# A change to a kernel

A Trainium2 kernel in raw Bass. Each change is traced through the code before it is run; then its result is given, and at the end why.

## The inputs

From the reference program:

~~~python
D_MODEL = 1024
BATCH = 1
SEQ = 512
DEPTH = 2
N_MEM = 256
XA_HEADS = 4
XA_HD = D_MODEL // XA_HEADS
W_A = D_MODEL
H_A = 8
HD_A = W_A // H_A
CONV_A = 4
C_RG = 8.0
W_B = D_MODEL // 2
POOL_WINDOWS = (2, 4, 8, 16)
G_B = len(POOL_WINDOWS)
HD_B = W_B // G_B
IN_AB = 2 * W_A + W_B
OUT_AB = W_A + W_B
CONV_C = 31
D_FF = 3 * D_MODEL
CONV_F = 3
EPS = 1e-6
N_EVEN = (DEPTH + 1) // 2
N_ODD = DEPTH // 2
DEPTH_2 = 1
GRID_W = 64
HEAD_DIM = 64
RWKV_HEADS = 8
RWKV_WIDTH = RWKV_HEADS * HEAD_DIM
DECAY_RANK = 64
ICLR_RANK = 64
GATE_RANK = 128
NA_HEADS = 8
NA_WIDTH = NA_HEADS * HEAD_DIM
NA_MAX_WIN_ROWS = 8
NA_WIN_COLS = 16
N_GROUPS = 4
EXPERTS_PER_GROUP = 8
N_EXPERTS = N_GROUPS * EXPERTS_PER_GROUP
D_EXPERT = 256
TOP_K_IN_GROUP = 2
RMS_EPS = 1e-6
GN_EPS = 64e-5
NEG_INF = -1e30
RWKV_COLS = 3 * RWKV_WIDTH + 2 * DECAY_RANK + 2 * ICLR_RANK + GATE_RANK
NA_COLS = 3 * NA_WIDTH
GATE_COLS = 2 * D_MODEL
IN_COLS = RWKV_COLS + NA_COLS + GATE_COLS
def setup_inputs(seed=0):
    out = dict(first_inputs(seed))
    for name, value in second_inputs(seed + 1).items():
        if name != "x":
            out[name + "_2"] = value
    return out
def setup_inputs(seed=0):
    import zlib
    import numpy as np
    out = dict(_drawn_inputs(seed))
    spreads = {}
    factors = {'a_gate_x_b': 4.694,
     'a_gate_a_b': 8.0,
     'c_b_pw1': 3.386,
     'c_ln_b': 3.149,
     'xa_norm': 4.07,
     'xa_mem_norm': 2.908,
     'lnx_g_2': 2.937,
     'lnx_b_2': 6.447,
     'q_gain_2': 8.0,
     'k_gain_2': 8.0,
     'rpb_2': 7.654,
     'b_gate_2': 8.0,
     'b_router_group_2': 46.943,
     'b_router_expert_2': 3.135}
    for name, (base, spread) in spreads.items():
        noise = np.random.default_rng([zlib.crc32(name.encode()), seed]).standard_normal(out[name].shape)
        drawn = base * np.exp(spread * noise) if base else spread * noise
        out[name] = __import__('jax').numpy.asarray(drawn.astype(out[name].dtype))
    for name, factor in factors.items():
        out[name] = (out[name] * factor).astype(out[name].dtype)
    return out
~~~

## The kernel

This version passes the check below. Parts that the changes do not touch are left out, as marked.

~~~python
from contextlib import ExitStack
import numpy as np
import concourse.bass as bass
from concourse import mybir
F32 = mybir.dt.float32
F32R = mybir.dt.float32r
U8 = mybir.dt.uint8
U32 = mybir.dt.uint32
ALU = mybir.AluOpType
ACT = mybir.ActivationFunctionType
AX_X = mybir.AxisListType.X
P = 128
D = 1024
S = 512
# ... lines 15 to 26 left out
HEAD = 64
# ... lines 28 to 32 left out
CHUNK = 64
# ... lines 34 to 36 left out
LEVELS = 6
# ... lines 38 to 57 left out
    at, n = {}, 0
    for key, _, _ in _vector_names():
        at[key] = n
# ... lines 61 to 63 left out
        at[key] = n
        n += taps * width // P
    for key in ("q_gain", "k_gain"):
        at[key] = n
        n += 1
    return at, n
def _plan():
    plan = [("ab_in", h) for h in range(8)] + [("pool_in", i) for i in range(2)]
    plan += [("ab_out_a", i) for i in range(4)] + [("ab_out_b", i) for i in range(2)]
    for l in range(DEPTH):
# ... lines 74 to 77 left out
        for p in range(3):
            plan += [(f"up{l}", 8 * p + i) for i in range(8)] + [(f"down{l}", 4 * p + i) for i in range(4)]
# ... lines 80 to 85 left out
def _consts():
    p = np.arange(P)
    c = {"ident": np.eye(P), "head_ones": (p[:, None] // HEAD == p[None, :] // HEAD)}
    t = np.arange(16)
    for g, w in enumerate(POOL_WINDOWS):
        c[f"pool{g}"] = np.broadcast_to(1.0 / np.minimum(t + 1, w), (P, 16))
    col = np.arange(GRID_W)
# ... lines 93 to 96 left out
    c["gn_eps"] = np.full((P, 1), GN_EPS)
    c["kk_eps"] = np.full((P, 1), 1e-12)
    c["ones"] = np.ones((P, P))
    c["seg8"] = np.broadcast_to((np.arange(32) % 8 != 0), (P, 32))
    c["seg4"] = np.broadcast_to((np.arange(16) % 4 != 0), (P, 16))
# ... lines 102 to 112 stand in the diff
    p = np.arange(P)
    c = {"before": p[:, None] < p[None, :], "one32": np.ones((P, 32)),
         "block": np.broadcast_to(np.arange(SPARE), (P, SPARE)),
         "expert": np.broadcast_to(np.arange(N_EXPERTS), (P, N_EXPERTS)),
         "above": np.broadcast_to(N_EXPERTS - 1.0 - np.arange(N_EXPERTS), (P, N_EXPERTS)),
         "row": p[:, None] + P * np.arange(3)[None, :],
# ... lines 119 to 130 stand in the diff
    for k, v in arrays.items():
        at[k] = (n, v.shape[1])
        n += v.shape[1]
    return at, n
class Line:
    counting = True
    def __init__(self, sem, step=1):
        self.sem, self.step, self.count, self.value = sem, step, 0, {}
    def mark(self, *event):
        self.count += self.step
        assert self.value.get(event, self.count) == self.count, event
        self.value[event] = self.count
        return self.sem, self.step
    def at(self, *event):
        return self.sem, (self.value.get(event, self.step) if Line.counting else self.value[event])
    def now(self):
        return self.sem, self.count
class Counting:
    def matmul(self, *args, **kw):
        return self
    transpose = activation = tensor_tensor = scalar_tensor_tensor = tensor_scalar = tensor_copy = matmul
    tensor_reduce = tensor_tensor_scan = copy_predicated = reciprocal = memset = matmul
    dma_start = indirect_dma_start = matmul
    def then_inc(self, *args):
        return self
    def wait_ge(self, *args):
        return self
def build(nc, stream, vectors, consts, rconsts, x_in, mem_in, gates_w, group_w, lora_w,
# ... lines 159 to 161 left out
    def line(name, step=1):
        lines.append(Line(stack.enter_context(nc.semaphore(name)), step))
# ... lines 164 to 166 left out
    def sb(ctx, name, shape, dt=F32):
        return ctx.enter_context(nc.sbuf_tensor(name, shape, dt))
# ... lines 169 to 177 left out
    bank = [stack.enter_context(nc.psum_tensor(f"bank{i}", [P, S], F32)) for i in range(8)]
    def const(name):
        a, n = c_at[name]
        return cst[:, a:a + n]
# ... lines 182 to 238 left out
        p_shift = sb(ph, "p_shift", [P, 2, S])
        p_mu0 = sb(ph, "p_mu0", [P, 15])
        p_rcol = sb(ph, "p_rstd_col", [P, 4])
        p_gain8 = sb(ph, "p_gain8", [P, 1])
    first_half.close()
# ... lines 244 to 250 stand in the diff
        rw_kk = sb(ph, "rw_kk", [P, S])
        rw_ksum = sb(ph, "rw_ksum", [P, 2, S])
        rw_tokV = sb(ph, "rw_tok_V", [P, 4, P])
        rw_tail = sb(ph, "rw_tail", [P, 2, S])
        rw = []
# ... lines 256 to 263 stand in the diff
        na_v = sb(ph, "na_v", [P, 4, RW])
        na_qk = sb(ph, "na_qk", [P, 2, S])
        na_bias = sb(ph, "na_bias", [P, 14, GRID_W])
        na_score = sb(ph, "na_score", [P, 4, S])
        na_pT = sb(ph, "na_pT", [P, 4, S])
# ... lines 269 to 318 left out
    pool_rw = [line(f"pool_rwkv{d}") for d in range(2)]
# ... lines 320 to 341 left out
    def take_bank(T, name, freed_by, *event):
        b = bank_turn[0] % 7
        assert bank_of.get(name, b) == b, name
        bank_turn[0] += 1
        if bank_freed[b]:
            T.wait_ge(*bank_freed[b][0].at(*bank_freed[b][1]))
        bank_freed[b] = (freed_by, event)
        bank_of[name] = b
        return bank[b]
    def held(*name):
        return bank[bank_of[name]]
# ... lines 353 to 364 left out
    def act_take(A, n):
        for m in new_splits(n):
# ... lines 367 to 369 left out
            A.activation(ring(m)["hi"][m % SLOTS][:, :], ring(m)["raw"][m % RAW][:, :],
                         ACT.Copy).then_inc(*w_hi.mark(m))
# ... lines 372 to 376 left out
    def matmul(T, out_ap, lhsT, rhs, first=True, last=True):
        return T.matmul(out_ap, lhsT, rhs, start=first, stop=last, skip_group_check=True)
# ... lines 379 to 382 left out
    def project(T, n, cols, c, acts, tiles, b, done, event, ready=None, width=S):
# ... lines 384 to 393 left out
        return V.scalar_tensor_tensor(out=out_ap, in0=in0, scalar=scalar, in1=in1, op0=op0, op1=op1)
    def ts(V, out_ap, a, s1, s2, op0, op1=None):
# ... lines 396 to 401 left out
    def act_norm_tile(A, i, j, x_ready, xg_free=None, square_free=None):
# ... lines 403 to 419 left out
    def pe_norm_sum(T, i, j, bank7_free=None):
# ... lines 421 to 423 left out
        matmul(T, bank[7][:, :], const("ones"), square[:, j % 2, :], j == 0, j == KT - 1).then_inc(
            *pe_norm.mark(i, "sum", j))
    def act_norm_root(A, i):
        A.wait_ge(*pe_norm.at(i, "sum", KT - 1))
        A.activation(root[:, :], bank[7][:, :], ACT.Sqrt, scale=1.0 / D, bias=const("eps")).then_inc(
# ... lines 429 to 434 left out
    def pe_out(T, units, cols, acts, tiles, done, tag, i=None, ready=None):
# ... lines 436 to 452 left out
    def dve_out(V, units, cols, done, added, tag, i=None, bias=None):
# ... lines 454 to 498 left out
        for half, (mine, ahead) in enumerate(ab_heads_of):
# ... lines 500 to 516 left out
        for half, (mine, ahead) in enumerate(ab_heads_of):
# ... lines 518 to 541 left out
    def act_mixer(A):
        A.wait_ge(*dve_ab.at("s"))
        A.activation(decay_e, decay_s, ACT.Exp, scale=-1.0).then_inc(*act_ab.mark("decay_exp"))
        for half, (mine, ahead) in enumerate(ab_heads_of):
# ... lines 546 to 581 left out
            for h4, h in enumerate(mine):
                A.wait_ge(*dve_ab.at("ya", h))
                A.activation(ab_y_hi[:, h, :], ab_gate[:, h4, :], ACT.Copy).then_inc(*act_ab.mark("y_hi", h))
        for n in units_of("ab_out_a", 4):
            act_take(A, n)
        for g in range(4):
            A.wait_ge(*pe_ab.at("xa", KT - 1))
            A.wait_ge(*dve_ab.at("grouped", g))
            A.activation(ab_y_hi[:, g, :], ab_ga[:, g, :], ACT.Copy).then_inc(*act_ab.mark("yb_hi", g))
# ... lines 591 to 623 left out
        for half, (mine, ahead) in enumerate(ab_heads_of):
# ... lines 625 to 716 left out
    def pe_xa_stage(T, l):
# ... lines 718 to 733 left out
        for u in range(4):
# ... lines 735 to 737 left out
            for t in range(2):
                b = take_bank(T, (l, "v", u, t), dve_xa, l, "v", u, t)
                rows = slice(t * P, (t + 1) * P)
# ... lines 741 to 904 left out
    def act_ffn(A, l):
        m, i = ffn[l], f_norm_before(l)
        A.wait_ge(*normed(i))
        for p in range(3):
            for j in range(KT):
# ... lines 910 to 920 left out
                A.activation(m["hi"][p % 2][:, j, :], m["u"][:, s, :], ACT.Copy).then_inc(*act_f.mark(l, "hi", ch))
# ... lines 922 to 961 left out
    def pe_conformer(T):
# ... lines 963 to 984 left out
        for j in range(KT):
            T.wait_ge(*act_c.at("square", j))
            matmul(T, b[:, :], const("ones"), square[:, j % 2, :], j == 0, j == KT - 1).then_inc(*pe_c.mark("var", j))
        pe_out(T, units_of("pw2", 4), 2 * P, (c_s_hi, c_s_lo), range(KT), pe_c, ("x",), 4,
               ready=lambda k: dve_c.at("s_lo", k))
    def act_conformer(A):
        A.wait_ge(*normed(3))
        n_diag = 0
        for j in range(KT):
# ... lines 994 to 1001 left out
            for k in c_order:
                if n_diag >= 4:
                    A.wait_ge(*pe_c.at("conv", n_diag - 4))
                A.activation(c_diag[:, n_diag % 4, :], const("ident"), ACT.Copy, scale=c_tap(j)(k)).then_inc(
# ... lines 1006 to 1008 left out
        A.activation(c_mu[:, :], held("c_mean")[:, :], ACT.Copy, scale=1.0 / D).then_inc(*act_c.mark("mean"))
# ... lines 1010 to 1015 left out
        A.activation(c_mu[:, :], held("c_var")[:, :], ACT.Sqrt, scale=1.0 / D, bias=const("eps")).then_inc(
            *act_c.mark("root"))
        for j in range(KT):
# ... lines 1019 to 1021 left out
            A.activation(c_s_hi[:, j, :], c_h[:, j, :], ACT.Copy).then_inc(*act_c.mark("s_hi", j))
# ... lines 1023 to 1114 left out
    def pe_second(T):
# ... lines 1116 to 1124 left out
        for u in range(2):
# ... lines 1126 to 1128 left out
            for t in range(4):
                rows = slice(t * P, (t + 1) * P)
# ... lines 1131 to 1136 left out
        for t in range(4):
            for c in range(2):
# ... lines 1139 to 1142 left out
                matmul(T, b[:, :], const("head_ones"), square[:, c, :]).then_inc(*pe_p.mark("qk_sum", t, c))
# ... lines 1144 to 1149 left out
    def act_second(A):
        A.wait_ge(*x_spilled.at("x"))
        for s, (name, u, c, mu) in enumerate(p_shifts):
# ... lines 1153 to 1157 left out
            A.activation(shift_target(s), p_shift[:, s % 2, :], ACT.Copy, scale=p_mu0[:, mu:mu + 1]).then_inc(
# ... lines 1159 to 1165 left out
        for t in range(4):
            act_take(A, place[("na_qk", t)])
            for c in range(2):
# ... lines 1169 to 1173 left out
                A.activation(root[:, :], held("qk_sum", t, c)[:, :], ACT.Sqrt, scale=1.0 / HEAD,
                             bias=const("eps")).then_inc(*act_p.mark("qk_root", t, c))
# ... lines 1176 to 1182 left out
    def dve_second(V):
# ... lines 1184 to 1188 left out
        ts(V, p_gain8[:, :], vcol("q_gain"), HEAD ** -0.5, None, ALU.mult).then_inc(*dve_p.mark("gain8"))
# ... lines 1190 to 1246 left out
                advance(dirs)
                advance(others)
            others.append(tail(t))
        while others:
            advance(others)
# ... lines 1252 to 1266 stand in the diff
    up_low = [(1, 0), (0, 1)]
    chunk_order = [list(range(8)), list(range(8))[::-1]]
    def rkv_of(t):
        return [rw_rkv[:, t % 2, m, :] for m in range(3)]
    def wait_second(E):
# ... lines 1272 to 1278 left out
    def sp_mixers(Y):
        wait_second(Y)
        Y.dma_start(rw_c[:, :], rconsts).then_inc(*rw_const_load.mark("constants"))
        Y.dma_start(rw_masks_f32, level_masks.rearrange("p m c -> p (m c)")).then_inc(*rw_const_load.mark("masks"))
        Y.dma_start(rw_up[:, :, :], lora_w).then_inc(*rw_const_load.mark("up"))
# ... lines 1284 to 1287 left out
        def tail(t):
            for step in range(TAIL_STEPS):
                if step == 4 and t + 2 < 4:
# ... lines 1291 to 1295 left out
        def attention():
            Y.dma_start(na_v[:, :, :], p_spill[36:40].rearrange("t p c -> p t c")).then_inc(*na_v_load.mark("v"))
            for t in range(4):
# ... lines 1299 to 1302 left out
                for par in range(2):
# ... lines 1304 to 1306 left out
                    for a in range(2):
                        Y.dma_start(na_bias[a * HEAD:(a + 1) * HEAD, :, :],
                                    bias_na[h, 1 - a:15 - a, :, :].rearrange("m q k -> q m k")).then_inc(
                            *na_bias_load[a].mark(h))
                    for step in range(6):
# ... lines 1312 to 1315 left out
    def pe_mixers(T):
        wait_second(T)
        T.wait_ge(*rw_const_load.at("up"))
        def quarter(t):
            T.wait_ge(*act_kk.at("square", t))
            b = take_bank(T, ("kk", t), act_kk, "root", t)
            matmul(T, b[:, :], const("head_ones"), rw_temps[0][0]).then_inc(*pe_kk.mark("sum", t))
            b = take_bank(T, ("tokV", t), act_kk, "tokV", t)
            T.wait_ge(*rkv_load[t % 2][2].at(t))
            for i in range(4):
                mm = T.transpose(b[:, i * P:(i + 1) * P], rkv_of(t)[2][:, i * P:(i + 1) * P], const("ident"))
            mm.then_inc(*pe_kk.mark("tokV", t))
            return [direction(t, d) for d in range(2)]
        def direction(t, d):
            done, by_act, by_dve = pe_rw[d], act_rw[d], dve_rw[d]
            one = rw[d]
            R, A_, B, K, Bh, Kh = [one[m][:, :] for m in ("R", "A", "B", "K", "Bh", "Kh")]
            rows, cols = slice(d * HEAD, (d + 1) * HEAD), slice(t * P, (t + 1) * P)
            b = take_bank(T, ("lw", t, d), by_act, "lw", t)
            matmul(T, b[:, :], rw_up[rows, 0, cols], wl[rows, :]).then_inc(*done.mark("lw", t))
            b = take_bank(T, ("a", t, d), by_act, "a", t)
            matmul(T, b[:, :], rw_up[rows, 1, cols], al[rows, :]).then_inc(*done.mark("a", t))
            yield
            yield
            b = take_bank(T, ("At", t, d), by_act, "At", t, 1)
            T.wait_ge(*by_dve.at("A", t))
            for i in range(4):
# ... lines 1343 to 1355 stand in the diff
            yield
            products("KA", K, A_, by_dve, "lak")
# ... lines 1358 to 1379 stand in the diff
                if l == 2:
                    products("KR", K, R, by_dve, "Lrk")
                if l == 3 or l == 4:
                    name, src = (("tokB", Bh), ("tokK", Kh))[l - 3]
                    b = take_bank(T, (name, t, d), by_act, name, t)
                    T.wait_ge(*pool_rw[d].at(name, t))
# ... lines 1386 to 1409 stand in the diff
            b_eo = [take_bank(T, ("MN", t, d, e), by_dve, "N", t, e) for e in range(2)]
            UW, tokB, tokK = one["UW"], one["tokB"], one["tokK"]
            for par in range(2):
                hc = slice(par * HEAD, (par + 1) * HEAD)
                for c in range(8):
                    i, rows, b = c // 2, slice((c % 2) * HEAD, (c % 2 + 1) * HEAD), b_eo[c % 2]
                    o, o2 = slice(i * HEAD, (i + 1) * HEAD), slice((4 + i) * HEAD, (5 + i) * HEAD)
                    matmul(T, b[hc, o], UW[rows, par, i, HEAD:P], tokB[rows, i, hc])
# ... lines 1418 to 1441 stand in the diff
                b = take_bank(T, ("S", t, d, step), by_dve, "S", t, step)
                c = order[step]
                T.wait_ge(*by_dve.at("S", t, step - 1))
                for par in range(2):
                    hc = slice(par * HEAD, (par + 1) * HEAD)
                    mm = matmul(T, b[hc, 0:HEAD], one["MT"][hc, c, :], one["S"][hc, c, :])
# ... lines 1448 to 1456 stand in the diff
        def tail(t):
            yield
            b = take_bank(T, ("tail_sum", t), dve_tail, "centred", t)
            T.wait_ge(*act_tail.at("y", t))
            matmul(T, b[:, :], const("head_ones"), rw_tail[:, 0, :]).then_inc(*pe_tail.mark("sum", t))
# ... lines 1462 to 1464 left out
            matmul(T, b[:, :], const("head_ones"), rw_tail[:, 1, :]).then_inc(*pe_tail.mark("var", t))
# ... lines 1466 to 1469 left out
            matmul(T, b[:, :], const("head_ones"), rw_ksum[:, t % 2, :]).then_inc(*pe_tail.mark("bonus", t))
# ... lines 1471 to 1473 left out
        def attention():
            for h in range(8):
                t, hc = h // 2, slice((h % 2) * HEAD, (h % 2 + 1) * HEAD)
                yield
                for qt in range(4):
# ... lines 1479 to 1482 left out
                    matmul(T, b[:, :], na_qk[hc, 0, qt * P:(qt + 1) * P], na_qk[hc, 1, :]).then_inc(
# ... lines 1484 to 1487 left out
                for k in range(4):
                    b = take_bank(T, ("na_t", h, k), act_na, "pT", h, k)
                    for qt in range(4):
                        if k == 0:
                            T.wait_ge(*dve_na.at("p", h, qt))
                        mm = T.transpose(b[:, qt * P:(qt + 1) * P], na_score[:, qt, k * P:(k + 1) * P], const("ident"))
# ... lines 1494 to 1500 left out
                for k in range(4):
                    T.wait_ge(*act_na.at("pT", h, k))
                    mm = matmul(T, b[hc, :], na_v[:, k, h * HEAD:(h + 1) * HEAD], na_pT[:, k, :], k == 0, k == 3)
                mm.then_inc(*pe_na.mark("out", h))
        side_by_side(quarter, tail, attention)
    def act_mixers(A):
        wait_second(A)
        A.wait_ge(*rw_const_load.at("up"))
        A.wait_ge(*dve_kk.at("masks"))
        def quarter(t):
            if t:
                for d in range(2):
                    A.wait_ge(*pe_rw[d].at("y", t - 1))
                    A.wait_ge(*pool_rw[d].at("MT", t - 1))
# ... lines 1515 to 1518 left out
            A.activation(rw_temps[0][2], held("kk", t)[:, :], ACT.Sqrt, scale=1.0, bias=const("kk_eps")).then_inc(
                *act_kk.mark("root", t))
            A.wait_ge(*pe_kk.at("tokV", t))
            A.activation(rw_tokV[:, :, :], quad(held("tokV", t)), ACT.Copy).then_inc(*act_kk.mark("tokV", t))
            return [direction(t, d) for d in range(2)]
        def direction(t, d):
            done, by_pe, by_dve = act_rw[d], pe_rw[d], dve_rw[d]
# ... lines 1526 to 1529 left out
            A.wait_ge(*by_pe.at("lw", t))
            A.wait_ge(*dve_kk.at("kk", t))
            A.activation(t0, held("lw", t, d)[:, :], ACT.Sigmoid, bias=vcol(w0, t)).then_inc(*done.mark("lw", t))
            A.wait_ge(*by_pe.at("a", t))
            A.activation(t1, held("a", t, d)[:, :], ACT.Sigmoid, bias=vcol(a0, t)).then_inc(*done.mark("a", t))
            yield
            A.wait_ge(*by_dve.at("cumulative", t))
            A.wait_ge(*by_dve.at("rest", t))
            A.activation(one["DC"][:, :], by_chunk(t2)[:, :, CHUNK - 1], ACT.Exp).then_inc(*done.mark("DC", t))
            A.activation(one["R"][:, :], dR, ACT.Exp).then_inc(*done.mark("R", t))
            A.activation(one["A"][:, :], dA, ACT.Exp).then_inc(*done.mark("A", t))
            A.activation(one["B"][:, :], dR, ACT.Exp, scale=-1.0).then_inc(*done.mark("B", t))
            A.wait_ge(*by_dve.at("B", t))
            A.activation(dH, dH, ACT.Exp).then_inc(*done.mark("H", t))
            yield
            A.wait_ge(*by_pe.at("At", t))
# ... lines 1546 to 1565 stand in the diff
                    A.wait_ge(*by_pe.at(name, t))
                    A.activation(one[name][:, :, :], quad(held(name, t, d)), ACT.Copy).then_inc(*done.mark(name, t))
                yield
            for par in range(2):
                A.wait_ge(*by_pe.at("UW", t, par))
                A.activation(one["UW"][:, par, :, :], quad(held("UW", t, d, par)), ACT.Copy).then_inc(
                    *done.mark("UW", t, par))
            yield
            for step in range(8):
                yield
        def tail(t):
# ... lines 1577 to 1579 left out
            A.activation(rw_tail[:, 0, :], bank[7][:, :], ACT.Copy).then_inc(*act_tail.mark("y", t))
# ... lines 1581 to 1585 left out
            A.activation(rw_tail[:, 1, :], held("tail_var", t)[:, :], ACT.Sqrt, scale=1.0 / HEAD,
                         bias=const("gn_eps")).then_inc(*act_tail.mark("root", t))
            for step in range(TAIL_STEPS - 2):
                yield
        def attention():
            for h in range(8):
                hc = slice((h % 2) * HEAD, (h % 2 + 1) * HEAD)
# ... lines 1593 to 1603 left out
                for k in range(4):
                    A.wait_ge(*pe_na.at("t", h, k))
                    A.activation(na_pT[:, k, :], held("na_t", h, k)[:, :], ACT.Copy).then_inc(
# ... lines 1607 to 1613 left out
                A.activation(na_out[hc, :], held("na_o", h)[hc, :], ACT.Copy).then_inc(*act_na.mark("out", h))
        side_by_side(quarter, tail, attention)
    def dve_mixers(V):
        wait_second(V)
        V.wait_ge(*rw_const_load.at("up"))
        V.tensor_copy(rw_masks[:, :, :].rearrange("p m c -> p (m c)"), rw_masks_f32).then_inc(*dve_kk.mark("masks"))
# ... lines 1620 to 1622 left out
        def quarter(t):
            if t:
                for d in range(2):
                    V.wait_ge(*pe_rw[d].at("y", t - 1))
                    V.wait_ge(*pool_rw[d].at("MT", t - 1))
# ... lines 1628 to 1634 left out
        def direction(t, d):
            done, by_pe, by_act = dve_rw[d], pe_rw[d], act_rw[d]
# ... lines 1637 to 1639 left out
            R, A_, B, K, Bh, Kh = [one[m][:, :] for m in ("R", "A", "B", "K", "Bh", "Kh")]
            MT, N_, St = one["MT"], one["N"], one["S"]
            t0, t1, t2, t3 = rw_temps[d]
            up, low = up_low[d]
# ... lines 1644 to 1646 left out
            V.wait_ge(*by_act.at("a", t))
# ... lines 1648 to 1654 left out
            V.tensor_tensor_scan(t2, rconst("reset"), t0, 0.0, ALU.mult, ALU.add).then_inc(*done.mark("cumulative", t))
            V.wait_ge(*done.now())
            V.tensor_tensor(t3, t2, t0, ALU.subtract).then_inc(*done.mark("before", t))
            total = by_chunk(t2)[:, :, CHUNK - 1:CHUNK].to_broadcast([P, 8, CHUNK])
# ... lines 1659 to 1664 left out
            V.wait_ge(*by_act.at("R", t))
            V.tensor_tensor(R, R, r_, ALU.mult).then_inc(*done.mark("R", t))
            V.wait_ge(*by_act.at("A", t))
            stt(V, A_, A_, -1.0, kk, ALU.mult, ALU.mult).then_inc(*done.mark("A", t))
            V.wait_ge(*by_act.at("B", t))
# ... lines 1670 to 1706 stand in the diff
            V.wait_ge(*pool_rw[d].at("MT", t))
            for e in range(2):
                mn = held("MN", t, d, e)[:, :].rearrange("p (m c j) -> p m c j", m=2, c=4)
                V.tensor_tensor(even_odd(MT[:, :, :])[:, e], even_odd(MT[:, :, :])[:, e], mn[:, 0], ALU.add).then_inc(
# ... lines 1711 to 1717 stand in the diff
                yield
                c, c_next = order[step], order[step + 1]
                V.wait_ge(*by_pe.at("S", t, step))
                if step == 0:
                    V.wait_ge(*done.at("N", t, 1))
                V.tensor_tensor(St[:, c_next, :], held("S", t, d, step)[:, 0:HEAD], N_[:, c, :], ALU.add).then_inc(
                    *done.mark("S", t, step))
            yield
        def tail(t):
# ... lines 1727 to 1730 left out
            stt(V, yt, held("tail_sum", t)[:, :], -1.0 / HEAD, yt, ALU.mult, ALU.add).then_inc(
# ... lines 1732 to 1740 left out
            V.wait_ge(*pool_rw[1].at("ksum", t))
# ... lines 1742 to 1751 left out
        def attention():
            for h in range(8):
                yield
                for qt in range(4):
                    st = na_stat[:, qt, :]
                    rows = na_bias[:, 6 - 2 * qt:14 - 2 * qt, :].rearrange("p m k -> p (m k)")
# ... lines 1758 to 1761 left out
                    V.tensor_tensor(na_score[:, qt, :], held("na_s", h, qt)[:, :], rows, ALU.add).then_inc(
# ... lines 1763 to 1779 left out
    def pool_mixers(G):
        wait_second(G)
        G.wait_ge(*rw_const_load.at("up"))
        def quarter(t):
            return [direction(t, d) for d in range(2)]
        def direction(t, d):
            done, by_act, by_dve = pool_rw[d], act_rw[d], dve_rw[d]
# ... lines 1787 to 1790 left out
            G.wait_ge(*by_dve.at("kd", t))
# ... lines 1792 to 1797 left out
            else:
                G.wait_ge(*pool_rw[0].at("ksum", t))
                G.tensor_tensor(ksum, ksum, Kh, ALU.add).then_inc(*done.mark("ksum", t))
            G.wait_ge(*by_act.at("H", t))
            G.wait_ge(*done.now())
# ... lines 1803 to 1810 stand in the diff
                *done.mark("MT", t))
            for step in range(DIR_STEPS - 1):
                yield
        def tail(t):
            for step in range(TAIL_STEPS):
                yield
        def attention():
            for h in range(8):
                for a in range(2):
                    G.wait_ge(*na_bias_load[a].at(h))
                G.tensor_tensor(na_bias[:, :, :], na_bias[:, :, :],
                                const("na_mask").unsqueeze(1).to_broadcast([P, 14, GRID_W]), ALU.add).then_inc(
                    *pool_na.mark("bias", h))
                for step in range(6):
# ... lines 1825 to 1867 left out
    def act_combine(A):
        wait_mixers(A)
        for side, name in enumerate(("o_rwkv", "o_na")):
# ... lines 1871 to 1873 left out
            for k in range(4):
                A.activation(mix_y_hi[:, k, :], mix_y[:, side, k, :], ACT.Copy).then_inc(*act_mix.mark("y_hi", side, k))
            for half in range(2):
                act_take(A, place[(name, half)])
                if side:
                    for j in range(4 * half, 4 * half + 4):
                        A.wait_ge(*dve_mix.at("sum", j))
                        A.activation(mix_z_hi[:, j, :], mix_gate[:, j % 4, :], ACT.Copy).then_inc(
# ... lines 1882 to 1964 left out
        row = (3 * e + u) * P
# ... lines 1966 to 1971 left out
    def sp_experts(Y):
# ... lines 1973 to 1981 left out
        for t in range(4):
            Y.dma_start(h_rows[t * P:(t + 1) * P, :], row_of(t, slice(0, D))).then_inc(*h_store.mark(t))
# ... lines 1984 to 2001 left out
    def pe_rows_of_tile(T, j):
# ... lines 2003 to 2006 left out
        mm.then_inc(*pe_e.mark("rows", j))
    def pe_turn_rows(T, k):
        T.wait_ge(*row_load[k % ROWS_AHEAD].at(k))
        for half in range(2):
# ... lines 2011 to 2019 left out
        for half, m in enumerate(gate_at(k)):
# ... lines 2021 to 2040 left out
        for half in range(2):
# ... lines 2042 to 2090 left out
    def act_rows_of_tile(A, j):
        i = j % 2
        A.wait_ge(*(pe_e.at("rows", j - 2) if j >= 2 else pe_e.at("logits")))
        A.activation(square[:, i, :], x[:, j, :], ACT.Identity, scale=vcol("norm2_g", j)).then_inc(*act_e.mark("h", j))
        A.wait_ge(*pe_e.at("rows", j))
# ... lines 2096 to 2099 left out
    def act_use(A, m):
        for n in unit_splits(m):
# ... lines 2102 to 2107 left out
            A.activation(e_hi_of(n)[:, :], e_raws[n % RAWS], ACT.Copy).then_inc(*e_hi.mark(n))
    def act_turn_rows(A, k):
        for half in range(2):
# ... lines 2111 to 2113 left out
            A.activation(e_h_hi[:, k % 2, 4 * half:4 * half + 4, :],
                         held("turn", k, half)[:, :].rearrange("p (k c) -> p k c", k=4), ACT.Copy).then_inc(
                *act_e.mark("h_hi", k, half))
    def act_experts(A):
# ... lines 2118 to 2128 left out
        for k in range(BLOCKS + 1):
# ... lines 2130 to 2139 left out
            if k >= 1:
# ... lines 2141 to 2144 left out
                A.activation(e_y_row[:, (k - 1) % 2, 0:S], held("down", k - 1, 0)[:, :], ACT.Copy).then_inc(
                    *act_e.mark("y", k - 1))
            if k < BLOCKS:
                A.wait_ge(*pe_e.at("turn_he", k))
                A.activation(e_he_hi[:, k % 2, :, :],
                             held("turn_he", k)[:, 0:2 * P].rearrange("p (k c) -> p k c", k=2), ACT.Copy).then_inc(
# ... lines 2151 to 2157 left out
    def dve_first_of(V, name, dst, values, top, n, seg, tmp_ap):
# ... lines 2159 to 2161 left out
        V.tensor_tensor_scan(flat(tmp_ap), const(seg), flat(dst), 0.0, ALU.mult, ALU.add).then_inc(
# ... lines 2163 to 2217 left out
        for c, one in enumerate((r_one1, r_one2)):
# ... lines 2219 to 2222 left out
        V.tensor_tensor(r_both, r_choice[0], r_choice[1], ALU.add).then_inc(*dve_e.mark("both"))
# ... lines 2224 to 2261 left out
        V.tensor_tensor(sq3, econst("block").unsqueeze(2).to_broadcast([P, SPARE, 32]),
                        r_ended.unsqueeze(1).to_broadcast([P, SPARE, 32]), ALU.is_ge).then_inc(*dve_e.mark("owners"))
# ... lines 2264 to 2269 left out
            V.tensor_tensor(e_w_index[:, :, u], r_owner, econst("row")[:, u:u + 1].to_broadcast([P, SPARE]),
                            ALU.add).then_inc(*dve_e.mark("w_index", u))
# ... lines 2272 to 2277 left out
        for half in range(2):
# ... lines 2279 to 2320 left out
    def pool_gather(G, dst, src, index, limit=None):
# ... lines 2322 to 2324 left out
        return G.indirect_dma_start(dst, None, src, at_rows, bounds_check=limit, oob_is_err=False)
# ... lines 2326 to 2423 left out
        for one in lines:
# ... lines 2425 to 2436 left out
def _unit_arrays(inp):
# ... lines 2438 to 2451 left out
    for l in range(DEPTH):
        for m in "kvqo":
            w[f"w{m}{l}"] = pack(inp[f"xa_w{m}"][l], 2 * P)
        up = inp["f_w_up"][l]
# ... lines 2456 to 2475 left out
    return np.stack([w[name][i] for name, i in _plan()])
# ... lines 2477 to 2480 left out
    return np.concatenate([gate_up, down], axis=1).reshape(-1, UNIT)
# ... lines 2482 to 2533 left out
~~~

## The check

Each version is built for the chip and then run in the instruction-level simulator with its race detector on. The run must end, and the outputs must be finite and agree with the reference within bounds. A version can fail by a data race, a semaphore race, a deadlock, NaN or inf, wrong values, a read of memory that it has not written, or a refusal by the build. The simulator fills memory that was never written with NaN and refuses most reads of bytes that still belong to an earlier tile. The race detector takes semaphore waits and drains, with what follows from them, as order. Queue order serves between TensorE's matmuls and transposes, except in the row-tile case below; on another engine it does not order a compute instruction's write after an earlier compute instruction's read, whatever the distance. It also counts as data races, when nothing orders them, two engines on one PSUM bank and 32-partition quadrant, reads included; two matmuls from different row tiles of one tiling mode into one bank and quadrant; and two Pool instructions in which different Q7 cores both read or both write the same 16 partitions, the cores being counted from each operand's start partition. A wait on an engine's compute instruction covers its earlier compute instructions. Most reads of SBUF or PSUM bytes last written under another tensor's name are refused, padding included.

## Change 1, to the kernel above

~~~diff
--- before.py
+++ after.py
@@ -102,11 +102,10 @@
     return {k: np.ascontiguousarray(v, np.float32) for k, v in c.items()}
 def _rwkv_consts():
     p = np.arange(P)
-    t, s = p[:, None], p[None, :]
-    same = t // CHUNK == s // CHUNK
-    c = {"ident2": (t % HEAD == np.arange(HEAD)[None, :])}
-    c["strict0"], c["incl0"] = same & (t > s), same & (t >= s)
-    c["strict1"], c["incl1"] = same & (t < s), same & (t <= s)
+    t, s = p[:, None] % CHUNK, np.arange(CHUNK)[None, :]
+    c = {"ident2": t == s}
+    c["strict0"], c["incl0"] = t > s, t >= s
+    c["strict1"], c["incl1"] = t < s, t <= s
     c["reset"] = np.broadcast_to(np.arange(S) % CHUNK != 0, (P, S))
     return {k: np.ascontiguousarray(v, np.float32) for k, v in c.items()}
 def _expert_consts():
@@ -119,12 +118,12 @@
          "token": p[:, None] + P * np.arange(4)[None, :]}
     return {k: np.ascontiguousarray(v, np.float32) for k, v in c.items()}
 def _level_masks():
-    t, s = np.arange(P)[:, None], np.arange(P)[None, :]
+    t, s = np.arange(P)[:, None] % CHUNK, np.arange(CHUNK)[None, :]
     masks = []
     for l in range(LEVELS):
         half = 1 << l
         block = (t // (2 * half) == s // (2 * half)) & (t // half > s // half)
-        masks += [block, block.T]
+        masks += [block, (t // (2 * half) == s // (2 * half)) & (t // half < s // half)]
     return np.ascontiguousarray(np.stack(masks, axis=1).astype(np.float32))
 def _places(arrays):
     at, n = {}, 0
@@ -244,7 +243,7 @@
     with ExitStack() as ph:
         rc_at, n_rc = _places(_rwkv_consts())
         rw_c = sb(ph, "rw_constants", [P, n_rc])
-        rw_masks = sb(ph, "rw_level_masks", [P, 2 * LEVELS, P], U8)
+        rw_masks = sb(ph, "rw_level_masks", [P, 2 * LEVELS, HEAD], U8)
         rw_up = sb(ph, "rw_lora_w", [P, 3, RW])
         rw_omka = sb(ph, "rw_omka", [P, 4])
         rw_rkv = sb(ph, "rw_rkv", [P, 2, 3, S])
@@ -256,8 +255,8 @@
         for d in range(2):
             one = {m: sb(ph, f"rw_{m}{d}", [P, S]) for m in ("R", "A", "B", "K", "Bh", "Kh")}
             one.update({f"tok{m}": sb(ph, f"rw_tok{m}{d}", [P, 4, P]) for m in "BK"})
-            one.update({m: sb(ph, f"rw_{m}{d}", [P, 2, 4, P]) for m in
-                        ("GA", "UW", "LT", "X", "XT", "U", "Lrb", "Lrk")})
+            one.update({m: sb(ph, f"rw_{m}{d}", [P, 2, 4, P]) for m in ("GA", "UW")})
+            one.update({m: sb(ph, f"rw_{m}{d}", [P, 8, HEAD]) for m in ("LT", "X", "XT", "U", "Lrb", "Lrk")})
             one.update({m: sb(ph, f"rw_{m}{d}", [P, 8, HEAD]) for m in ("MT", "N", "S")})
             one["DC"] = sb(ph, f"rw_DC{d}", [P, 8])
             rw.append(one)
@@ -1252,15 +1251,23 @@
     def rconst(name):
         a, n = rc_at[name]
         return rw_c[:, a:a + n]
-    def four(ap):
-        return ap.unsqueeze(1).to_broadcast([P, 4, P])
+    def block_at(par, e, i):
+        return 4 * (par ^ e) + i
+    def half_rows(e):
+        return slice(e * CHUNK, (e + 1) * CHUNK)
+    def repeated(ap, n):
+        return ap.unsqueeze(1).to_broadcast([P, n, HEAD])
+    def blocks(b, n):
+        return b[:, 0:n * HEAD].rearrange("p (n c) -> p n c", c=HEAD)
+    def fours(q):
+        return slice(4 * q, 4 * q + 4)
     def quad(b):
         return b[:, :].rearrange("p (t c) -> p t c", t=4)
     def by_chunk(ap):
         return ap.rearrange("p (c t) -> p c t", t=CHUNK)
     def even_odd(ap):
         return ap.rearrange("p (i e) j -> p e i j", e=2)
-    rw_masks_f32 = x[:, 3:6, :].rearrange("p a b -> p (a b)")
+    rw_masks_f32 = x[:, 3:5, :].rearrange("p a b -> p (a b)")[:, 0:2 * LEVELS * HEAD]
     rw_temps = [[x[:, 3, :], x[:, 4, :], x[:, 5, :], x[:, 6, :]],
                 [x[:, 7, :], square[:, 0, :], square[:, 1, :], root[:, :]]]
     wl, al, gl = x[:, 0, :], x[:, 1, :], x[:, 2, :]
@@ -1343,13 +1350,19 @@
                 mm = T.transpose(b[:, i * P:(i + 1) * P], A_[:, i * P:(i + 1) * P], const("ident"))
             mm.then_inc(*done.mark("At", t))
             def products(name, lhs, rhs, freed_by, freed):
-                for par in range(2):
-                    b = take_bank(T, (name, t, d, par), freed_by, freed, t, par)
-                    rows = slice(par * HEAD, (par + 1) * HEAD)
+                for q in range(2):
+                    b = take_bank(T, (name, t, d, q), freed_by, freed, t, q)
                     for i in range(4):
-                        c = slice(i * P, (i + 1) * P)
-                        mm = matmul(T, b[:, c], lhs[rows, c], rhs[rows, c])
-                    mm.then_inc(*done.mark(name, t, par))
+                        for e in range(2):
+                            rows, c = half_rows(q ^ e), half_rows(2 * i + e)
+                            mm = matmul(T, b[half_rows(e), i * HEAD:(i + 1) * HEAD], lhs[rows, c], rhs[rows, c])
+                    mm.then_inc(*done.mark(name, t, q))
+            def block_products(b, lhs, rhs):
+                for n in range(8):
+                    for e in range(2):
+                        mm = matmul(T, b[half_rows(e), n * HEAD:(n + 1) * HEAD], one[lhs][half_rows(e), n, :],
+                                    one[rhs][half_rows(e), n, :])
+                return mm
             T.wait_ge(*by_dve.at("B", t))
             products("AB", A_, B, by_dve, "X0")
             products("BA", B, A_, by_act, "LT")
@@ -1358,22 +1371,22 @@
             yield
             b = take_bank(T, ("G", t, d), by_act, "G", t)
             T.wait_ge(*act_kk.at("tokV", t))
+            for q in range(2):
+                T.wait_ge(*by_dve.at("lak", t, q))
             for par in range(2):
-                T.wait_ge(*by_dve.at("lak", t, par))
                 for i in range(4):
-                    mm = matmul(T, b[:, (4 * par + i) * HEAD:(4 * par + i + 1) * HEAD], one["U"][:, par, i, :],
-                                rw_tokV[:, i, par * HEAD:(par + 1) * HEAD])
+                    for e in range(2):
+                        mm = matmul(T, b[half_rows(e), (4 * par + i) * HEAD:(4 * par + i + 1) * HEAD],
+                                    one["U"][half_rows(e), block_at(par, e, i), :],
+                                    rw_tokV[half_rows(e), i, par * HEAD:(par + 1) * HEAD])
             mm.then_inc(*done.mark("G", t))
             for l in range(1, LEVELS):
-                for par in range(2):
-                    b = take_bank(T, ("U", t, d, l, par), by_act, "U", t, l, par)
-                    if l == 1:
-                        T.wait_ge(*by_act.at("LT", t, par))
-                    else:
-                        T.wait_ge(*by_dve.at("XT", t, l - 1, par))
-                    for i in range(4):
-                        mm = matmul(T, b[:, i * P:(i + 1) * P], one["LT"][:, par, i, :], one["X"][:, par, i, :])
-                    mm.then_inc(*done.mark("U", t, l, par))
+                b = take_bank(T, ("U", t, d, l), by_act, "U", t, l)
+                if l == 1:
+                    T.wait_ge(*by_act.at("LT", t, 1))
+                else:
+                    T.wait_ge(*by_dve.at("XT", t, l - 1))
+                block_products(b, "LT", "X").then_inc(*done.mark("U", t, l))
                 yield
                 if l == 1:
                     products("BR", B, R, by_dve, "Lrb")
@@ -1386,24 +1399,21 @@
                     for i in range(4):
                         mm = T.transpose(b[:, i * P:(i + 1) * P], src[:, i * P:(i + 1) * P], const("ident"))
                     mm.then_inc(*done.mark(name, t))
-                for par in range(2):
-                    T.wait_ge(*by_act.at("U", t, l, par))
-                    if l < LEVELS - 1:
-                        b = take_bank(T, ("X", t, d, l, par), by_dve, "X", t, l, par)
-                        for i in range(4):
-                            mm = matmul(T, b[:, i * P:(i + 1) * P], one["XT"][:, par, i, :], one["U"][:, par, i, :])
-                        mm.then_inc(*done.mark("X", t, l, par))
-                    b = take_bank(T, ("XT", t, d, l, par), by_dve, "XT", t, l, par)
-                    for i in range(4):
-                        mm = matmul(T, b[:, i * P:(i + 1) * P], one["U"][:, par, i, :], one["XT"][:, par, i, :])
-                    mm.then_inc(*done.mark("XT", t, l, par))
+                T.wait_ge(*by_act.at("U", t, l))
+                if l < LEVELS - 1:
+                    b = take_bank(T, ("X", t, d, l), by_dve, "X", t, l)
+                    block_products(b, "XT", "U").then_inc(*done.mark("X", t, l))
+                b = take_bank(T, ("XT", t, d, l), by_dve, "XT", t, l)
+                block_products(b, "U", "XT").then_inc(*done.mark("XT", t, l))
                 yield
+            T.wait_ge(*by_dve.at("XT", t, LEVELS - 1))
+            T.wait_ge(*by_act.at("G", t))
             for par in range(2):
                 b = take_bank(T, ("UW", t, d, par), by_act, "UW", t, par)
-                T.wait_ge(*by_dve.at("XT", t, LEVELS - 1, par))
-                T.wait_ge(*by_act.at("G", t))
                 for i in range(4):
-                    mm = matmul(T, b[:, i * P:(i + 1) * P], one["XT"][:, par, i, :], one["GA"][:, par, i, :])
+                    for e in range(2):
+                        mm = matmul(T, b[half_rows(e), i * P:(i + 1) * P], one["XT"][half_rows(e), block_at(par, e, i), :],
+                                    one["GA"][half_rows(e), par, i, :])
                 mm.then_inc(*done.mark("UW", t, par))
             yield
             T.wait_ge(*by_act.at("UW", t, 1))
@@ -1418,24 +1428,29 @@
                     matmul(T, b[hc, o2], tokB[rows, i, hc], UW[rows, par, i, 0:HEAD], True, False)
                     mm = matmul(T, b[hc, o2], tokK[rows, i, hc], rw_tokV[rows, i, hc], False, True)
             mm.then_inc(*done.mark("MN", t))
-            b = take_bank(T, ("Z", t, d), by_dve, "Z", t)
-            for par in range(2):
-                T.wait_ge(*by_dve.at("Lrb", t, par))
-                for i in range(4):
-                    mm = matmul(T, b[par * HEAD:(par + 1) * HEAD, i * P:(i + 1) * P], UW[:, par, i, HEAD:P],
-                                one["Lrb"][:, par, i, :])
-            mm.then_inc(*done.mark("Z", t))
             opened = d == 1
             if not opened:
                 T.wait_ge(*(act_tail.at("y", t - 1) if t else act_norm.at(7, "root")))
-            for par in range(2):
-                hc = slice(par * HEAD, (par + 1) * HEAD)
-                T.wait_ge(*by_dve.at("Lrk", t, par))
+            def y_within(q):
+                T.wait_ge(*by_dve.at("Lrk", t, q))
                 for i in range(4):
-                    o = slice(i * P, (i + 1) * P)
-                    matmul(T, bank[7][hc, o], UW[:, par, i, 0:HEAD], one["Lrb"][:, par, i, :],
-                           not opened and i == 0, False)
-                    matmul(T, bank[7][hc, o], rw_tokV[:, i, hc], one["Lrk"][:, par, i, :], False, False)
+                    for e in range(2):
+                        par, n = q ^ e, 4 * q + i
+                        hc, o = half_rows(par), half_rows(2 * i + e)
+                        matmul(T, bank[7][hc, o], UW[half_rows(e), par, i, 0:HEAD], one["Lrb"][half_rows(e), n, :],
+                               not opened and q == 0 and i == 0, False)
+                        matmul(T, bank[7][hc, o], rw_tokV[half_rows(e), i, hc], one["Lrk"][half_rows(e), n, :],
+                               False, False)
+            y_within(0)
+            b_z = [take_bank(T, ("Z", t, d, e), by_dve, "Z", t, e) for e in range(2)]
+            for q in range(2):
+                for i in range(4):
+                    for e in range(2):
+                        par, n = q ^ e, 4 * q + i
+                        mm = matmul(T, b_z[e][half_rows(par), i * HEAD:(i + 1) * HEAD], UW[half_rows(e), par, i, HEAD:P],
+                                    one["Lrb"][half_rows(e), n, :])
+            mm.then_inc(*done.mark("Z", t))
+            y_within(1)
             order = chunk_order[d]
             for step in range(7):
                 yield
@@ -1448,9 +1463,9 @@
                 mm.then_inc(*done.mark("S", t, step))
             yield
             T.wait_ge(*by_dve.at("S", t, 6))
-            for par in range(2):
-                hc = slice(par * HEAD, (par + 1) * HEAD)
-                for c in range(8):
+            for c in range(8):
+                for par in range(2):
+                    hc = slice(par * HEAD, (par + 1) * HEAD)
                     o = slice(c * CHUNK, (c + 1) * CHUNK)
                     mm = matmul(T, bank[7][hc, o], one["S"][hc, c, :], R[hc, o], False, d == 1 and c == 7)
             mm.then_inc(*done.mark("y", t))
@@ -1546,20 +1561,18 @@
             for par in range(2):
                 A.activation(one["GA"][:, par, :, HEAD:P], quad(held("At", t, d))[:, :, par * HEAD:(par + 1) * HEAD],
                              ACT.Copy).then_inc(*done.mark("At", t, par))
-            for par in range(2):
-                A.wait_ge(*by_dve.at("XT", t, 0, par))
-                A.activation(one["LT"][:, par, :, :], quad(held("BA", t, d, par)), ACT.Copy).then_inc(
-                    *done.mark("LT", t, par))
+            for q in range(2):
+                A.wait_ge(*by_dve.at("XT0", t, q))
+                A.activation(one["LT"][:, fours(q), :], blocks(held("BA", t, d, q), 4), ACT.Copy).then_inc(
+                    *done.mark("LT", t, q))
             yield
             yield
             A.wait_ge(*by_pe.at("G", t))
             A.activation(one["GA"][:, :, :, 0:HEAD], held("G", t, d)[:, :].rearrange("p (a t c) -> p a t c", a=2, t=4),
                          ACT.Copy).then_inc(*done.mark("G", t))
             for l in range(1, LEVELS):
-                for par in range(2):
-                    A.wait_ge(*by_pe.at("U", t, l, par))
-                    A.activation(one["U"][:, par, :, :], quad(held("U", t, d, l, par)), ACT.Copy).then_inc(
-                        *done.mark("U", t, l, par))
+                A.wait_ge(*by_pe.at("U", t, l))
+                A.activation(one["U"][:, :, :], blocks(held("U", t, d, l), 8), ACT.Copy).then_inc(*done.mark("U", t, l))
                 yield
                 if l == 3 or l == 4:
                     name = ("tokB", "tokK")[l - 3]
@@ -1670,37 +1683,36 @@
             V.tensor_tensor(K, B, Kh, ALU.mult).then_inc(*done.mark("K", t))
             V.tensor_tensor(B, B, Bh, ALU.mult).then_inc(*done.mark("B", t))
             yield
-            for par in range(2):
-                V.wait_ge(*by_pe.at("AB", t, par))
-                V.wait_ge(*pool_rw[d].at("XT", t, 1))
-                V.copy_predicated(one["X"][:, par, :, :], four(rw_masks[:, low, :]),
-                                  quad(held("AB", t, d, par))).then_inc(*done.mark("X0", t, par))
-            for par in range(2):
-                V.wait_ge(*by_pe.at("BA", t, par))
-                V.copy_predicated(one["XT"][:, par, :, :], four(rw_masks[:, up, :]),
-                                  quad(held("BA", t, d, par))).then_inc(*done.mark("XT", t, 0, par))
-            yield
-            for par in range(2):
-                V.wait_ge(*by_pe.at("KA", t, par))
-                V.tensor_tensor(one["U"][:, par, :, :], quad(held("KA", t, d, par)), four(rconst(f"strict{up}")),
-                                ALU.mult).then_inc(*done.mark("lak", t, par))
+            for q in range(2):
+                V.wait_ge(*by_pe.at("AB", t, q))
+                V.wait_ge(*pool_rw[d].at("XT", t))
+                V.copy_predicated(one["X"][:, fours(q), :], repeated(rw_masks[:, low, :], 4),
+                                  blocks(held("AB", t, d, q), 4)).then_inc(*done.mark("X0", t, q))
+            for q in range(2):
+                V.wait_ge(*by_pe.at("BA", t, q))
+                V.copy_predicated(one["XT"][:, fours(q), :], repeated(rw_masks[:, up, :], 4),
+                                  blocks(held("BA", t, d, q), 4)).then_inc(*done.mark("XT0", t, q))
+            yield
+            for q in range(2):
+                V.wait_ge(*by_pe.at("KA", t, q))
+                V.tensor_tensor(one["U"][:, fours(q), :], blocks(held("KA", t, d, q), 4),
+                                repeated(rconst(f"strict{up}"), 4), ALU.mult).then_inc(*done.mark("lak", t, q))
             yield
             for l in range(1, LEVELS):
                 yield
                 if l == 1 or l == 2:
                     name, product = (("Lrb", "BR"), ("Lrk", "KR"))[l - 1]
-                    for par in range(2):
-                        V.wait_ge(*by_pe.at(product, t, par))
-                        V.tensor_tensor(one[name][:, par, :, :], quad(held(product, t, d, par)),
-                                        four(rconst(f"incl{up}")), ALU.mult).then_inc(*done.mark(name, t, par))
-                for par in range(2):
-                    if l < LEVELS - 1:
-                        V.wait_ge(*by_pe.at("X", t, l, par))
-                        V.copy_predicated(one["X"][:, par, :, :], four(rw_masks[:, 2 * l + low, :]),
-                                          quad(held("X", t, d, l, par))).then_inc(*done.mark("X", t, l, par))
-                    V.wait_ge(*by_pe.at("XT", t, l, par))
-                    V.copy_predicated(one["XT"][:, par, :, :], four(rw_masks[:, 2 * l + up, :]),
-                                      quad(held("XT", t, d, l, par))).then_inc(*done.mark("XT", t, l, par))
+                    for q in range(2):
+                        V.wait_ge(*by_pe.at(product, t, q))
+                        V.tensor_tensor(one[name][:, fours(q), :], blocks(held(product, t, d, q), 4),
+                                        repeated(rconst(f"incl{up}"), 4), ALU.mult).then_inc(*done.mark(name, t, q))
+                if l < LEVELS - 1:
+                    V.wait_ge(*by_pe.at("X", t, l))
+                    V.copy_predicated(one["X"][:, :, :], repeated(rw_masks[:, 2 * l + low, :], 8),
+                                      blocks(held("X", t, d, l), 8)).then_inc(*done.mark("X", t, l))
+                V.wait_ge(*by_pe.at("XT", t, l))
+                V.copy_predicated(one["XT"][:, :, :], repeated(rw_masks[:, 2 * l + up, :], 8),
+                                  blocks(held("XT", t, d, l), 8)).then_inc(*done.mark("XT", t, l))
                 yield
             yield
             V.wait_ge(*by_pe.at("MN", t))
@@ -1711,7 +1723,9 @@
                     *done.mark("MT", t, e))
                 V.tensor_copy(even_odd(N_[:, :, :])[:, e], mn[:, 1]).then_inc(*done.mark("N", t, e))
             V.wait_ge(*by_pe.at("Z", t))
-            V.tensor_tensor(R, R, held("Z", t, d)[:, :], ALU.add).then_inc(*done.mark("Z", t))
+            for e in range(2):
+                chunks = R.rearrange("p (i e c) -> p e i c", e=2, c=CHUNK)[:, e]
+                V.tensor_tensor(chunks, chunks, blocks(held("Z", t, d, e), 4), ALU.add).then_inc(*done.mark("Z", t, e))
             order = chunk_order[d]
             V.memset(St[:, order[0], :], 0.0).then_inc(*done.mark("S", t, -1))
             for step in range(7):
@@ -1803,8 +1817,7 @@
             G.tensor_tensor(Kh, Kh, dH, ALU.mult).then_inc(*done.mark("tokK", t))
             G.tensor_tensor(Bh, Bh, dH, ALU.mult).then_inc(*done.mark("tokB", t))
             for m in ("X", "XT"):
-                for par in range(2):
-                    G.tensor_copy(one[m][:, par, :, :], four(const("ident"))).then_inc(*done.mark(m, t, par))
+                G.tensor_copy(one[m][:, :, :], repeated(rconst("ident2"), 8)).then_inc(*done.mark(m, t))
             G.wait_ge(*by_act.at("DC", t))
             G.tensor_tensor(one["MT"][:, :, :], rconst("ident2").unsqueeze(1).to_broadcast([P, 8, HEAD]),
                             one["DC"][:, :].unsqueeze(2).to_broadcast([P, 8, HEAD]), ALU.mult).then_inc(
~~~

### Trace

1. The hunks, in the diff's order.
- `_rwkv_consts`, `_level_masks`: constants shrink from [P,128] to [P,64] per item; masks become [P,12,64].
- Buffers: `rw_masks` [P,12,64] U8; `LT, X, XT, U, Lrb, Lrk` go from [P,2,4,128] to [P,8,64].
- Helpers: `block_at`, `half_rows`, `repeated`, `blocks`, `fours`; `rw_masks_f32` becomes 768 columns of `x[:, 3:5]`.
- PE: `products` and `block_products` use 64-row operands; `G`, the levels, `UW`, `Z` and the bank 7 sums are rewritten; `Z` takes two banks; the final `y` loop swaps its nesting.
- ACT: `LT` waits on `XT0`; one `U` copy per level.
- DVE: events `X0`, `XT0`, `X`, `XT`, `Lrb`, `Lrk`; `Z` is added in two halves.
- Pool: one `X` and one `XT` initialisation each.

2. Constants. `t = p % 64`, `s = 0..63`, so `ident2` is 1 at p%64 = s, and `strict`/`incl` are the within-chunk triangles. The second level mask is the transpose condition inside 64 columns. The mask staging needs 2·6·64 = 768 floats; `x[:, 3:5, :]` holds 1024. The copy target is 12·64 = 768 columns, so the sizes agree. The declaration of the DRAM input is left out. SBUF use falls.

3. Does the block layout match between producer and readers? In `products`, bank q, output half e, column block i takes head q^e and chunk 2i+e. DVE stores it at block n = 4q+i. A reader wanting head par at half e needs q = par^e, which is `block_at` = 4·(par^e)+i. For par=1, e=0, i=2 that is block 6: q=1, head 1, chunk 4. `rw_tokV[half_rows(e), i, ...]` holds chunk 2i+e on the same partitions. The values agree in `G`, `UW` and, with `par = q ^ e`, in `y_within`.

4. Are operand partitions legal? Each changed matmul takes both operands from the same half, starting at 0 or 64, and writes 64 partitions starting at 0 or 64. The widest block product ends at column 8·64 = 512 fp32, exactly one bank.

5. Row tiles in one PSUM quadrant. The Trainium skill's PSUM page says different row tiles cannot access one bank at once and software must synchronise them.
- `products`: in bank q, half e always comes from row half q^e. q=0 gives 0→0, 1→1; q=1 gives 1→0, 0→1, in another bank. One row tile per quadrant per bank.
- `block_products`, `G`, `UW`: row half e writes output half e.
- `Z`: `b_z[e]` receives only row half e, whichever `par` it writes.
These hold within each use. Reuse of such a bank goes through the reader named in `take_bank`.

6. Level dependences. At l=1 PE waits for `LT(t,1)`; ACT waited for `XT0(t,1)` first, and DVE issued both `X0` before that. The l=1 `U` copy waits for PE `U(t,1)`, issued after `G` read the old `U`. At l=3, PE waits for DVE `XT(t,2)`, which follows `X(t,2)`. DVE overwrites `XT` only after PE `XT(t,l)`, which covers the earlier `X` product reading it. At l=5 no `X` is produced or awaited. The merged waits cover every merged buffer.

7. Initialisation. Pool writes all 8 blocks of `X`, then `XT`. DVE waits for pool `("XT", t)`, the later of the two. The partial predicated writes therefore meet initialised bytes. `ident2` comes under the constants load already awaited through `up`.

8. Does removal of the `Lrb` wait before `Z` matter? `y_within(0)` waits for `Lrk(t,0)`. DVE marks both `Lrb` at l=1 on the same line and `Lrk` at l=2, so the larger count includes them. R is split as `(i e c)`; `[:, e]` selects chunks e, 2+e, 4+e, 6+e, as in `b_z[e]`.

9. Can the extra `Z` bank deadlock? Per direction this stretch takes two `MN` banks and two `Z` banks. With both directions that is 8 takes over 7 banks. If nothing else intervenes, the eighth waits for `N(t,0)` of the first direction, which DVE reaches from an already issued `MN` and pool `MT`. No cycle appears. The neighbouring attention takes are partly left out.

10. Bank 7, run by hand. Old code used all 128 rows for the within-chunk sums, hence a single row tile. The new code has `par, n = q ^ e, 4 * q + i` and `hc = half_rows(par)`, with operands at `half_rows(e)`.
- q=0, i=0, e=0: rows 0-63 write partitions 0-63, columns 0-63. e=1: rows 64-127 write partitions 64-127.
- q=0, i=3, e=0: rows 0-63 write partitions 0-63, columns 384-447.
- q=1, i=0, e=0: rows 0-63 write partitions 64-127. e=1: rows 64-127 write partitions 0-63, columns 64-127.
So bank 7, quadrants 0 and 1, get matmuls from row tile 0 in `y_within(0)` and row tile 1 in `y_within(1)`, both in the 64-row, 64-column mode. The mirrored case holds for quadrants 2 and 3.

11. Is anything ordering these two calls? `y_within(0)` carries no `then_inc`. Between it and `y_within(1)` come `take_bank` for the two `Z` banks, 16 `Z` matmuls and `T.wait_ge(*by_dve.at("Lrk", t, 1))`. The last waits on DVE work from level 2, fed by `KR`, issued long before. The `take_bank` waits are for releases of banks filled by earlier takes, and no reader waits for `y_within(0)`. The first increment after it is `Z`, and PE waits for nothing derived from that before `y_within(1)`. The `Z` matmuls are only queue order, which does not serve across row tiles. There is no `yield` in between. The suspicion stands.

12. Start flags. With `not opened and q == 0 and i == 0`, each half of bank 7 is cleared once, by its own e. Later columns find clear bits and overwrite, then the `tokV` product adds. The accumulation itself is right if ordered.

13. Final `y`. Row half par writes output half par. The wait on DVE `S(t,6)` passes through PE `S` marks issued after `y_within(1)`, so that change of row tile is ordered. Across directions, d=0's `y_within(1)` and d=1's `y_within(0)` also change row tiles in bank 7; no printed wait in d=1 depends on the former, a second instance of the same fault.

14. Weighing: layouts, masks, merged waits and bank rotation hold on the printed lines. The failure met first should be the unordered pair of row tiles writing bank 7 at t=0, d=0. It depends on no data and recurs each quarter. The forecast is a data race; the doubt is whether the separating `Z` matmuls are accepted as order.

Verdict before the run: it fails with a data race (chance of passing: 23 in 100).

### Result

The version failed with a data race.

~~~text
PsumBankConflict: PSUM bank conflict (core 0): PE WRITE(bank7) and the earlier PE WRITE(bank7) both use PSUM bank 7, partitions 64-95, and nothing orders them: the earlier instruction is PE instruction #8681 and engine PE is only synchronized with PE instructions through #8607. PSUM collision: two Tensor Engine matmuls from different row tiles (stationary operands at SBUF partitions 64 and 0, tiling mode 64x64) write the same PSUM bank quadrant (partitions 64-127 and 64-127) without ordering. The PE array runs different row tiles of one tiling mode concurrently; on trn2 this is NRT error 1004 (PSUM_COLLISION) at 4 or more fp32 columns per matmul and silently wrong sums at 1-2 columns.
Prior Instruction I-10041 :  PE Matmult out=[dt.float32@bank7_set+33216:[[512, 64], [1, 64]]] in=[dt.float32@rw_Lrk0_set+32960:[[512, 64], [1, 64]], dt.float32@rw_tok_V_set+33216:[[512, 64], [1, 64]]] start_tensor_calc=False stop_tensor_calc=False tile_size=(64, 64) tile_position=(64, 64) 
Current Instruction I-10061 :  PE Matmult wait:S[dve_rwkv0]>=23 out=[dt.float32@bank7_set+32768:[[512, 64], [1, 64]]] in=[dt.float32@rw_Lrb0_set+256:[[512, 64], [1, 64]], dt.float32@rw_UW0_set+512:[[1024, 64], [1, 64]]] start_tensor_calc=False stop_tensor_calc=False tile_size=(64, 64) tile_position=(0, 64) 
~~~

## Trying a fix

Steps 10 and 11 found it: prior tile (64, 64), column 448, is `y_within(0)`, q=0, i=3, e=1; current tile (0, 64), column 0, is `y_within(1)`, q=1, i=0, e=0. Both reach partitions 64-127. Step 13's crossing from direction 0 to 1 needs a wait too.

~~~diff
--- before.py
+++ after.py
@@ -1432,4 +1432,6 @@
             if not opened:
                 T.wait_ge(*(act_tail.at("y", t - 1) if t else act_norm.at(7, "root")))
+            else:
+                T.wait_ge(*pe_rw[0].at("within", t))
             def y_within(q):
                 T.wait_ge(*by_dve.at("Lrk", t, q))
@@ -1440,6 +1442,7 @@
                         matmul(T, bank[7][hc, o], UW[half_rows(e), par, i, 0:HEAD], one["Lrb"][half_rows(e), n, :],
                                not opened and q == 0 and i == 0, False)
-                        matmul(T, bank[7][hc, o], rw_tokV[half_rows(e), i, hc], one["Lrk"][half_rows(e), n, :],
-                               False, False)
+                        mm = matmul(T, bank[7][hc, o], rw_tokV[half_rows(e), i, hc], one["Lrk"][half_rows(e), n, :],
+                                    False, False)
+                return mm
             y_within(0)
             b_z = [take_bank(T, ("Z", t, d, e), by_dve, "Z", t, e) for e in range(2)]
@@ -1451,5 +1454,6 @@
                                     one["Lrb"][half_rows(e), n, :])
             mm.then_inc(*done.mark("Z", t))
-            y_within(1)
+            T.wait_ge(*done.at("Z", t))
+            y_within(1).then_inc(*done.mark("within", t))
             order = chunk_order[d]
             for step in range(7):
~~~

The wait for `Z` covers the earlier `y_within(0)`, and direction 1 waits for direction 0's marked `y_within(1)`. Direction 0 opens bank 7, so its mark is issued first and no wait stands before its own increment. The final `y` already follows through `S`. The new mark shifts counts in both passes alike. The remaining risk is a later fault, in the `Z` halves or the tail, that this race hid; it looks small. Chance of passing: 85 in 100.

The patched version passed the check.

The run confirms that the waits order the two 64-row tiles in bank 7 and that neither wait deadlocks; the patched version was not run on a chip. The patch cures the fault and keeps the whole change. Waiting for `Z` also holds `y_within(1)` until the `Z` matmuls complete, an overlap that a mark on `y_within(0)` could keep. The wait between directions was not tested alone, so its need is unproven. Waits do stand before direction 0's `within` increment, the one for `Z` among them; what holds is that none of them is for `within`. That direction 0's mark is issued before direction 1 waits for it rests on `side_by_side`, which is partly left out; the run that ended agrees with it.

## Why change 1 failed

The rule is in the message, in the check's text and on the PSUM page of the Trainium skill: two row tiles of one tiling mode may not write one bank and quadrant without order, and queue order does not supply it. The kernel before the change used all 128 rows for the within-chunk sums, so no 64-row tiles alternated in them.

A chip would be harmed where two such matmuls overlap in time: the message and the skill give error 1004 at 4 or more columns, and these matmuls have 64.

The trace in hindsight. Steps 10 and 11 decided it. The first run settles that the queued `Z` matmuls give no order.
Step 1 is false in "constants shrink from [P,128] to [P,64] per item": `ident2` was already 64 wide and `reset` stays [P,S]; only the four `strict`/`incl` arrays and the level masks shrink.
Step 13's second instance, across directions, rests on the partly left-out `side_by_side` and was not reported. The patched version puts a wait there, but no run had that crossing unordered with the first fault mended.
Step 9 rests on left-out attention takes.

To carry over. When matmuls use fewer than 128 rows, as after a split into 64-row ones, list row tile, bank and output quadrant for each; where the row tile changes within one tiling mode on one bank and quadrant, find a wait or a drain that covers the earlier matmul, since TensorE queue order does not.
